# A change to a kernel

A Trainium2 kernel in Tile for eight cores. Each change is traced through the code before it is run; then its result is given, and at the end why.

## The inputs

From the reference program:

~~~python
D_MODEL = 1024
BATCH = 1
SEQ = 2048
DEPTH = 1
HEAD_DIM = 64
SWA_HEADS = 8
SWA_KV_HEADS = 2
SWA_GROUP = SWA_HEADS // SWA_KV_HEADS
WINDOW = 128
ATTN_BLOCK = 128
HG_HEADS = 4
HG_DK = 64
HG_DV = 64
HG_CHUNK = 16
MEM_LEN = 256
MEM_HEADS = 4
N_BUCKETS = 32
MAX_DISTANCE = 128
N_EXPERTS = 16
N_GROUPS = 4
EXPERTS_PER_GROUP = N_EXPERTS // N_GROUPS
TOP_K = 2
D_EXPERT = 512
MOE_BLOCK = 256
LN_EPS = 1e-5
RMS_EPS = 1e-6
ALPHA = (2 * DEPTH) ** 0.25
BETA = (8 * DEPTH) ** -0.25
SPLITS = (SWA_HEADS * HEAD_DIM, SWA_KV_HEADS * HEAD_DIM, SWA_KV_HEADS * HEAD_DIM,
          HG_HEADS * HG_DK, HG_HEADS * HG_DK, HG_HEADS * HG_DV, HG_HEADS * HG_DV,
          MEM_HEADS * HEAD_DIM)
IN_WIDTH = sum(SPLITS)
MIX_WIDTH = SWA_HEADS * HEAD_DIM + HG_HEADS * HG_DV + MEM_HEADS * HEAD_DIM
kernel_name = "hybrid_swa_hgrn2_memory_moe_deepnorm"
_drawn_inputs = setup_float32
def setup_float32(seed: int = 0) -> dict:
    key = jax.random.key(0)
    ks = jax.random.split(key, 20)
    def normal(k, shape, scale):
        return jax.random.normal(k, shape, jnp.float32) * scale
    col_scale = jnp.concatenate([jnp.full((wd,), s, jnp.float32) for wd, s in
                                 zip(SPLITS, (1.0, 1.0, BETA, 1.0, 1.0, BETA, 1.0, 1.0))])
    mem_scale = jnp.concatenate([jnp.ones((MEM_HEADS * HEAD_DIM,), jnp.float32),
                                 jnp.full((MEM_HEADS * HEAD_DIM,), BETA, jnp.float32)])
    return {
        "x": normal(ks[0], (BATCH, SEQ, D_MODEL), 1.0),
        "mem": normal(ks[1], (BATCH, MEM_LEN, D_MODEL), 1.0),
        "w_in": normal(ks[2], (DEPTH, D_MODEL, IN_WIDTH), D_MODEL ** -0.5) * col_scale,
        "b_in": normal(ks[3], (DEPTH, IN_WIDTH), 0.02),
        "w_mem_kv": normal(ks[4], (DEPTH, D_MODEL, 2 * MEM_HEADS * HEAD_DIM), D_MODEL ** -0.5) * mem_scale,
        "attn_sinks": normal(ks[5], (DEPTH, SWA_HEADS), 0.5),
        "rel_bias": normal(ks[6], (N_BUCKETS, SWA_HEADS), 0.5),
        "hgrn_lb_logits": normal(ks[7], (DEPTH, HG_HEADS * HG_DK), 1.0),
        "hgrn_norm": 1.0 + normal(ks[8], (DEPTH, HG_DV), 0.02),
        "w_out": normal(ks[9], (DEPTH, MIX_WIDTH, D_MODEL), MIX_WIDTH ** -0.5 * BETA),
        "ln1_g": 1.0 + normal(ks[10], (DEPTH, D_MODEL), 0.02),
        "ln1_b": normal(ks[11], (DEPTH, D_MODEL), 0.02),
        "w_router": normal(ks[12], (D_MODEL, N_EXPERTS), D_MODEL ** -0.5),
        "router_bias": normal(ks[13], (N_EXPERTS,), 0.01),
        "w_gate": normal(ks[14], (DEPTH, N_EXPERTS, D_MODEL, D_EXPERT), D_MODEL ** -0.5),
        "w_up": normal(ks[15], (DEPTH, N_EXPERTS, D_MODEL, D_EXPERT), D_MODEL ** -0.5),
        "w_down": normal(ks[16], (DEPTH, N_EXPERTS, D_EXPERT, D_MODEL), D_EXPERT ** -0.5 * BETA),
        "ln2_g": 1.0 + normal(ks[17], (DEPTH, D_MODEL), 0.02),
        "ln2_b": normal(ks[18], (DEPTH, D_MODEL), 0.02),
    }
def setup_float32(seed=0):
    import zlib
    import numpy as np
    out = dict(_drawn_inputs(seed))
    spreads = {}
    factors = {'attn_sinks': 8.0, 'hgrn_norm': 5.371, 'ln2_g': 2.879, 'ln2_b': 2.903}
    for name, (base, spread) in spreads.items():
        noise = np.random.default_rng([zlib.crc32(name.encode()), seed]).standard_normal(out[name].shape)
        drawn = base * np.exp(spread * noise) if base else spread * noise
        out[name] = __import__('jax').numpy.asarray(drawn.astype(out[name].dtype))
    for name, factor in factors.items():
        out[name] = (out[name] * factor).astype(out[name].dtype)
    return out
def setup_inputs():
    return {k: jnp.asarray(v).astype(jnp.bfloat16) for k, v in setup_float32(0).items()}
~~~

## The kernel

This version passes the check below. Parts that the changes do not touch are left out, as marked.

~~~python
import math
import ml_dtypes
# ... lines 3 to 8 stand in the diff
AF = mybir.ActivationFunctionType
OP = mybir.AluOpType
AX = mybir.AxisListType
RG = [list(range(8))]
ALPHA = 2.0 ** 0.25
LN_EPS = 1e-5
RMS_EPS = 1e-6
NEG = -1.0e30
CAP = 64
LEVELS = (128, 64, 32, 16)
MESH = ("core_a", "core_b", "hbm")
def input_shard_spec():
    return {
        "w_gate": (None, MESH, None, None),
        "w_up": (None, MESH, None, None),
        "w_down": (None, MESH, None, None),
    }
def _bucket_onehot():
# ... lines 27 to 29 left out
    oh = np.zeros((32, 128), np.float32)
    oh[b, d] = 1.0
    return oh
def _level_masks():
    s = np.arange(128)[:, None]
    t = np.arange(128)[None, :]
    out = []
    for z in LEVELS:
# ... lines 38 to 40 left out
    return np.stack(out, 1).astype(np.uint8)
def _flags():
    f = np.zeros((8, 128, 16), np.float32)
    for c in range(8):
        f[c, :, 0:8] = (np.arange(8) < c)[None, :]
        f[c, :, 8] = NEG if c == 0 else -NEG
    return f
def kernel(tc, ins, outs):
    nc = tc.nc
    out = outs[0]
    bf = ml_dtypes.bfloat16
# ... lines 52 to 58 stand in the diff
    for u in range(12):
        sel[u, u, :] = 1.0
    c_sel = const(sel.astype(bf), "c_sel")
    c_mask = const(_level_masks(), "c_mask")
    c_swap = const(np.roll(np.eye(128, dtype=np.float32), 64, 0).astype(bf), "c_swap")
    c_flags = const(_flags(), "c_flags")
    pid = nc.sync.partition_id()
    f_dram = nc.dram_tensor("f_dram", [8, 16384], BF16)
    from contextlib import ExitStack
    ctx = ExitStack()
    with ctx:
        per = ctx.enter_context(tc.sbuf_pool(name="per", bufs=1))
        psum = ctx.enter_context(tc.psum_pool(name="psum", bufs=8))
        def ps(dt=F32):
            if dt == F32:
                return psum.tile([128, 512], F32, name="ps", tag="ps")
            return psum.tile([128, 1024], BF16, name="psb", tag="ps")
        ev = [0]
        def evac(out_ap, in_ap, scale=None):
            ev[0] += 1
            if ev[0] % 2:
                if scale is None:
                    nc.vector.tensor_copy(out_ap, in_ap)
                else:
                    nc.vector.tensor_scalar(out_ap, in_ap, float(scale), None, OP.mult)
            else:
# ... lines 85 to 91 stand in the diff
        xr = per.tile([128, 3, 1024], BF16, name="xr")
        w_out = per.tile([128, 8, 1024], BF16, name="w_out")
        wg0 = per.tile([128, 8, 512], BF16, name="wg0")
# ... lines 95 to 101 stand in the diff
        iota64 = per.tile([128, 64], F32, name="iota64")
        mix = per.tile([128, 2, 1024], BF16, name="mix")
        nc.scalar.preload_act_table_set("natural_log_exp_and_others")
        nc.vector.memset(ones[:], 1.0)
# ... lines 106 to 115 stand in the diff
        bpad = fr.tile([128, 2048], BF16, name="bpad")
        nc.gpsimd.memset(bpad[:], 0.0)
# ... lines 118 to 163 stand in the diff
            for h in range(4):
                mm(
                    p[:, h * 128 : (h + 1) * 128],
                    lhsT=rel[:, hh * 4 + h : hh * 4 + h + 1].to_broadcast([32, 128]),
                    rhs=oh[:],
# ... lines 169 to 193 stand in the diff
            for k in range(8):
                nc.tensor.transpose(p[:, k * 128 : (k + 1) * 128], xr[:, t, k * 128 : (k + 1) * 128], ident[:])
            evac(xT[:, :, t * 128 : (t + 1) * 128], p[:].rearrange("p (k q) -> p k q", k=8))
        def proj_T(o_ap, lhs, lhs_b, lo, hi):
            mm(o_ap, lhsT=lhs_b, rhs=ones[:, 0 : hi - lo] if hi - lo <= 256 else None, start=True, stop=False)
            for k in range(8):
                mm(o_ap, lhsT=lhs(k), rhs=xT[:, k, lo:hi], start=False, stop=(k == 7))
        def proj_R(o_ap, t, lo, hi):
            mm(o_ap, lhsT=ones[:, 0:128], rhs=bpad[:, lo:hi], start=True, stop=False)
            for k in range(8):
                mm(o_ap, lhsT=xT[:, k, t * 128 : (t + 1) * 128], rhs=w_in[:, k, lo:hi], start=False, stop=(k == 7))
        pf = ps()
        for ct in range(2):
            c0 = 1024 + ct * 128
            proj_T(pf[:, ct * 256 : ct * 256 + 256], lambda k: w_in[:, k, c0 : c0 + 128], bpad[:, c0 : c0 + 128], 128, 384)
# ... lines 209 to 217 left out
        bcum = fr.tile([128, 4, 128], F32, name="bcum")
# ... lines 219 to 224 left out
        kb = fr.tile([128, 4, 128], F32, name="kb")
        nc.vector.tensor_tensor(kb[:], lkk[:].rearrange("p (u t) -> p u t", u=4), bcum[:], OP.subtract)
        pq = ps()
        for ct in range(2):
# ... lines 229 to 232 left out
        nc.scalar.activation(qth[:], pq[:], AF.Tanh, scale=0.5)
        nc.vector.scalar_tensor_tensor(
            qq[:].rearrange("p u t -> p (u t)"), qth[:], 1.0, pq[:], OP.add, OP.mult
# ... lines 236 to 239 left out
        for t in range(2):
            p = ps()
            proj_R(p[:], t + 1, 1280, 1792)
            nc.vector.tensor_copy(vh[:, t, :], p[:, 0:256])
            nc.scalar.activation(gth[:, t, :], p[:, 256:512], AF.Tanh, scale=0.5)
            nc.vector.scalar_tensor_tensor(gs[:, t, :], gth[:, t, :], 1.0, p[:, 256:512], OP.add, OP.mult)
        nc.gpsimd.tensor_tensor(
            gs[:].rearrange("p t (h d) -> p (t h) d", d=64),
            gs[:].rearrange("p t (h d) -> p (t h) d", d=64),
# ... lines 249 to 258 stand in the diff
                fr.tile([128, 512], F32, name="ke", tag="ke", bufs=2),
            )
        for li, z in enumerate(LEVELS):
            h = z // 2
            n = 512 // z
            bv = bcum[:].rearrange("p u (n z) -> p (u n) z", z=z)
            kv = kb[:].rearrange("p u (n z) -> p (u n) z", z=z)
            qv = qq[:].rearrange("p u (n z) -> p (u n) z", z=z)
            ref = bv[:, :, h - 1 : h].to_broadcast([128, n, h])
# ... lines 268 to 270 left out
            nc.vector.tensor_tensor(qev, bv[:, :, h:z], ref, OP.subtract)
            nc.gpsimd.tensor_tensor(kev, kv[:, :, 0:h], ref, OP.add)
            nc.scalar.activation(qev, qev, AF.Exp)
            nc.scalar.activation(
                kl[:, li].rearrange("p u (n z) -> p (u n) z", z=z)[:, :, 0:h], kev, AF.Exp
            )
            nc.vector.tensor_tensor(
                ql[:, li].rearrange("p u (n z) -> p (u n) z", z=z)[:, :, h:z], qev, qv[:, :, h:z], OP.mult
            )
        bv = bcum[:].rearrange("p u (n z) -> p (u n) z", z=8)
        qe, ke = qk_tmp()
        ref = bv[:, :, 3:4].to_broadcast([128, 64, 8])
        nc.vector.tensor_tensor(qe[:].rearrange("p (n z) -> p n z", z=8), bv, ref, OP.subtract)
        nc.gpsimd.tensor_tensor(
            ke[:].rearrange("p (n z) -> p n z", z=8), kb[:].rearrange("p u (n z) -> p (u n) z", z=8), ref, OP.add
        )
        nc.scalar.activation(qe[:], qe[:], AF.Exp)
        nc.scalar.activation(kl[:, 4].rearrange("p u t -> p (u t)"), ke[:], AF.Exp)
        nc.vector.tensor_tensor(
            ql[:, 4].rearrange("p u t -> p (u t)"), qe[:], qq[:].rearrange("p u t -> p (u t)"), OP.mult
        )
        qb = fr.tile([128, 4, 128], BF16, name="qb")
        qe, _ = qk_tmp()
        nc.scalar.activation(qe[:], bcum[:].rearrange("p u t -> p (u t)"), AF.Exp)
# ... lines 295 to 301 stand in the diff
        p = ps(BF16)
        for u in range(4):
            nc.tensor.transpose(p[:, u * 128 : (u + 1) * 128], kp[:, u, :], ident[:])
        kpt = fr.tile([128, 4, 128], BF16, name="kpt")
        nc.vector.tensor_copy(kpt[:], p[:, 0:512].rearrange("p (u k) -> p u k", u=4))
        pu = ps()
        for u in range(4):
            ct, blk = divmod(u, 2)
            mm(pu[:, u * 128 : (u + 1) * 128], lhsT=kpt[:, u, :], rhs=vh[:, blk, ct * 128 : ct * 128 + 128], start=True, stop=True)
        ud = fr.tile([128, 4, 64], F32, name="ud")
        puv = pu[:].rearrange("p (u v) -> p u v", u=4)
        nc.vector.tensor_copy(ud[0:64], puv[0:64, :, 0:64])
        nc.vector.tensor_copy(ud[64:128], puv[64:128, :, 64:128])
        msg = fr.tile([128, 2, 65], F32, name="msg")
        for ct in range(2):
# ... lines 317 to 323 stand in the diff
            inc = cc.remote_dma_broadcast_einops(allmsg[:], msg[:], remote_sem=r, repeat="R p c f -> S p R c f")
            cc.wait_inc(r, inc, acquire=[allmsg[:]])
        dm = fr.tile([128, 8, 2], F32, name="dm")
        fb = flags[:, 0:8].unsqueeze(2).to_broadcast([128, 8, 2])
        nc.vector.scalar_tensor_tensor(dm[:], allmsg[:, :, :, 64], -1.0, fb, OP.add, OP.mult)
        nc.vector.tensor_scalar(dm[:], dm[:], 1.0, None, OP.add)
        for ct in range(2):
            nc.gpsimd.tensor_tensor(
                allmsg[:, :, ct, 0:64], allmsg[:, :, ct, 0:64], flags[:, 0:8].unsqueeze(2).to_broadcast([128, 8, 64]), OP.mult
            )
        sin = fr.tile([128, 2, 2, 64], F32, name="sin")
        for ct in range(2):
            nc.vector.tensor_copy(sin[:, ct, 0, :], allmsg[:, 0, ct, 0:64])
            for rr in range(1, 7):
                nc.vector.scalar_tensor_tensor(
                    sin[:, ct, 0, :], sin[:, ct, 0, :], dm[:, rr, ct : ct + 1], allmsg[:, rr, ct, 0:64], OP.mult, OP.add
                )
# ... lines 341 to 353 stand in the diff
                r0 = par * 64
                for u in range(4):
                    mm(
                        p[:, u * 128 : (u + 1) * 128],
                        lhsT=kl[r0 : r0 + 64, li, u, :],
                        rhs=ql[r0 : r0 + 64, li, u, :],
# ... lines 360 to 370 stand in the diff
        for blk in range(2):
            p = ps()
            for h in range(4):
                ct, par = divmod(h, 2)
                o = p[:, h * 64 : (h + 1) * 64]
                mm(o, lhsT=sc[:, par, ct * 2 + blk, :], rhs=vh[:, blk, h * 64 : (h + 1) * 64], start=True, stop=False)
                mm(
                    o, lhsT=qb[:, ct * 2 + blk, :], rhs=sbd[:, ct * 2 + blk, par * 64 : par * 64 + 64], start=False, stop=True
                )
            nc.scalar.activation(hsq[:, blk, :], p[:, 0:256], AF.Square)
            nc.vector.tensor_reduce(
                hms[:, blk, :], hsq[:, blk, :].rearrange("p (h d) -> p h d", h=4), AX.X, OP.add
            )
            nc.vector.tensor_scalar(hms[:, blk, :], hms[:, blk, :], 4.0 / 64.0, 4.0 * 256.0 * RMS_EPS, OP.mult, OP.add)
            nc.gpsimd.tensor_tensor(hms[:, blk, :], hms[:, blk, :], nhalf[:, 0:4], OP.pow)
            nc.vector.tensor_tensor(
                ho[:, blk, :].rearrange("p (h d) -> p h d", h=4),
                p[:, 0:256].rearrange("p (h d) -> p h d", h=4),
                hms[:, blk, :].unsqueeze(2).to_broadcast([128, 4, 64]),
                OP.mult,
# ... lines 391 to 398 stand in the diff
        mm(p[:, 0:384], lhsT=bpad[:, 512:640], rhs=ones[:], start=True, stop=False)
        for k in range(8):
            mm(p[:, 0:384], lhsT=w_in[:, k, 512:640], rhs=xT[:, k, :], start=False, stop=(k == 7))
        nc.vector.tensor_copy(kTz[0:64, 0, 0, :], p[0:64, 0:384])
        nc.scalar.copy(kTz[64:128, 1, 1, :], p[64:128, 0:384])
        p = ps()
        mm(p[:, 0:384], lhsT=swap[:], rhs=kTz[:, 0, 0, :], start=True, stop=False)
        mm(p[:, 0:384], lhsT=swap[:], rhs=kTz[:, 1, 1, :], start=False, stop=True)
        nc.vector.tensor_copy(kTz[64:128, 0, 1, :], p[64:128, 0:384])
        nc.scalar.copy(kTz[0:64, 1, 0, :], p[0:64, 0:384])
        p = ps()
# ... lines 410 to 412 left out
        for jj in range(2):
            p = ps()
            for j2 in range(2):
                c0 = (jj * 2 + j2) * 128
                proj_T(p[:, j2 * 256 : j2 * 256 + 256], lambda k: w_in[:, k, c0 : c0 + 128], bpad[:, c0 : c0 + 128], 128, 384)
            evac(qT[:, jj * 2 : jj * 2 + 2, :], p[:].rearrange("p (j t) -> p j t", j=2), 0.125)
        mqT = fr.tile([128, 2, 256], BF16, name="mqT")
        p = ps()
        for ct in range(2):
            c0 = 1792 + ct * 128
            proj_T(p[:, ct * 256 : ct * 256 + 256], lambda k: w_in[:, k, c0 : c0 + 128], bpad[:, c0 : c0 + 128], 128, 384)
        evac(mqT[:], p[:].rearrange("p (c t) -> p c t", c=2), 0.125)
        memT = fr.tile([128, 8, 256], BF16, name="memT")
        for t in range(2):
            p = ps(BF16)
# ... lines 428 to 435 stand in the diff
                mm(
                    p[:, ct * 256 : ct * 256 + 256], lhsT=wmem[:, k, ct * 128 : ct * 128 + 128], rhs=memT[:, k, :],
                    start=(k == 0), stop=(k == 7),
                )
        pv = p[:].rearrange("p (c t) -> p c t", c=2)
        mkv = mkz[:].rearrange("p (c two) t -> p two c t", two=2)
        nc.vector.tensor_copy(mkv[0:64, 0], pv[0:64])
        nc.scalar.copy(mkv[64:128, 1], pv[64:128])
        mva = fr.tile([128, 2, 4, 65], BF16, name="mva")
        nc.vector.memset(mva[:], 1.0)
        p = ps()
        for kt in range(2):
            for k in range(8):
                mm(
                    p[:, kt * 256 : kt * 256 + 256], lhsT=memT[:, k, kt * 128 : kt * 128 + 128], rhs=wmem[:, k, 256:512],
# ... lines 451 to 459 stand in the diff
            bp_ = biasp0 if b == 0 else biasp
            for i in range(4):
                p = ps()
                for g in range(2):
                    h = i * 2 + g
                    for kbk in range(2):
                        o = p[:, g * 256 + kbk * 128 : g * 256 + kbk * 128 + 128]
                        mm(
                            o, lhsT=qT[:, i, b * 128 : b * 128 + 128],
                            rhs=kTz[:, i // 2, g, (b + kbk) * 128 : (b + kbk) * 128 + 128], start=True, stop=False,
                        )
                        mm(o, lhsT=(biasc if kbk else bp_)[:, h, :], rhs=ident[:], start=False, stop=True)
# ... lines 472 to 474 left out
            for ct in range(2):
# ... lines 476 to 492 left out
        for b in range(2):
            bp_ = biasp0 if b == 0 else biasp
            for g in range(2):
# ... lines 496 to 516 left out
                pv = p[:, 0:260].rearrange("p (j d) -> p j d", j=4)
# ... lines 518 to 534 left out
        for b in range(2):
            p = ps()
            for h in range(4):
                for kt in range(2):
                    mm(
# ... lines 540 to 542 left out
            pv = p[:, 0:260].rearrange("p (j d) -> p j d", j=4)
            rc = rec[:, b, 8:12]
            nc.vector.reciprocal(rc, pv[:, :, 64])
            nc.vector.tensor_tensor(
                mix[:, b, 768:1024].rearrange("p (j d) -> p j d", j=4), pv[:, :, 0:64],
                rc.unsqueeze(2).to_broadcast([128, 4, 64]), OP.mult,
            )
        fctx.close()
# ... lines 551 to 557 stand in the diff
        wd = [wd0[:], w2[:, 0:4, 1024:2048]]
        load_expert(1, wg[1], wu[1], wd[1])
        for b in range(2):
            p = ps(BF16)
            for k in range(8):
                nc.tensor.transpose(p[:, k * 128 : (k + 1) * 128], mix[:, b, k * 128 : (k + 1) * 128], ident[:])
# ... lines 564 to 586 stand in the diff
                for k in range(8):
                    mm(
# ... lines 589 to 609 stand in the diff
        nc.vector.tensor_tensor(se[:], sg[:], rb[:].unsqueeze(1).to_broadcast([128, 2, 16]), OP.add)
        s4 = se[:].rearrange("p b (g i) -> p (b g) i", i=4)
        hi = bk.tile([128, 8, 2], F32, name="hi")
        lo = bk.tile([128, 8, 2], F32, name="lo")
        nc.vector.tensor_tensor(hi[:], s4[:, :, 0:2], s4[:, :, 2:4], OP.max)
        nc.vector.tensor_tensor(lo[:], s4[:, :, 0:2], s4[:, :, 2:4], OP.min)
        m1 = bk.tile([128, 8], F32, name="m1")
        m2 = bk.tile([128, 8], F32, name="m2")
        t1 = bk.tile([128, 8], F32, name="t1")
        nc.vector.tensor_tensor(m1[:], hi[:, :, 0], hi[:, :, 1], OP.max)
        nc.vector.tensor_tensor(t1[:], hi[:, :, 0], hi[:, :, 1], OP.min)
        nc.vector.tensor_tensor(m2[:], lo[:, :, 0], lo[:, :, 1], OP.max)
        nc.vector.tensor_tensor(m2[:], m2[:], t1[:], OP.max)
        nc.vector.tensor_tensor(t1[:], m1[:], m2[:], OP.add)
        gm = bk.tile([128, 2], F32, name="gm")
# ... lines 625 to 651 left out
        ohd = bk.tile([128, 2, 2, 8, CAP], BF16, name="ohd")
        ohw = bk.tile([128, 2, 2, 4, 8, 16], BF16, name="ohw")
        for b in range(2):
            posv = pos[:, b, :].rearrange("p (s e) -> p e s", e=2)
            gwv = gw[:, b, :].rearrange("p (s e) -> p e s", e=2)
            for el in range(2):
                nc.vector.tensor_tensor(
                    ohd[:, b, el], iota64[:].unsqueeze(1).to_broadcast([128, 8, CAP]),
                    posv[:, el].unsqueeze(2).to_broadcast([128, 8, CAP]), OP.is_equal,
                )
                nc.gpsimd.tensor_tensor(
                    ohw[:, b, el].rearrange("p q s a -> p s q a"), ohd[:, b, el].rearrange("p s (q a) -> p s q a", q=4),
                    gwv[:, el].unsqueeze(2).unsqueeze(3).to_broadcast([128, 8, 4, 16]), OP.mult
                )
        send = [bk.tile([128, 8, 8, CAP], BF16, name=f"send{el}", tag="snd", bufs=2) for el in range(2)]
        recv = [bk.tile([128, 8, 8, CAP], BF16, name=f"recv{el}") for el in range(2)]
        for el in range(2):
            for d in range(8):
# ... lines 670 to 685 stand in the diff
            for el in range(2):
                for bq in range(4):
                    i = el * 4 + bq
                    nc.tensor.transpose(p[:, i * 128 : (i + 1) * 128], ohw[:, b, el, bq].rearrange("p s a -> p (s a)"), ident[:])
            evac(
# ... lines 691 to 697 stand in the diff
            yst = bk.tile([128, 8, 8, CAP], BF16, name=f"ys{el}", tag="snd", bufs=2)
            ysend = yst[:].rearrange("p (q s) d c -> p q (s d c)", q=4)
            for m in range(4):
                pg = ps()
                for k in range(8):
                    mm(pg[:], lhsT=wg[el][:, k, m * 128 : m * 128 + 128], rhs=recv[el][:, :, k, :], start=(k == 0), stop=(k == 7))
                pp = ps()
                for k in range(8):
                    mm(pp[:], lhsT=wu[el][:, k, m * 128 : m * 128 + 128], rhs=recv[el][:, :, k, :], start=(k == 0), stop=(k == 7))
                nc.scalar.activation(sil[:, m % 2, :], pg[:], AF.Silu)
                nc.vector.tensor_tensor(
                    hT[:, el, m].rearrange("p q s a -> p s q a"),
                    sil[:, m % 2, :].rearrange("p (s q a) -> p s q a", s=8, q=4),
                    pp[:].rearrange("p (s q a) -> p s q a", s=8, q=4), OP.mult
                )
            for bq in range(4):
                for n in range(2):
                    p = ps()
                    for m in range(4):
                        mm(
                            p[:], lhsT=hT[:, el, m, bq].rearrange("p s a -> p (s a)"), rhs=wd[el][:, m, n * 512 : n * 512 + 512],
# ... lines 719 to 748 stand in the diff
~~~

## The check

Each version is built for the chip and then run in the instruction-level simulator with its race detector on. The run must end, and the outputs must be finite and agree with the reference within bounds. A version can fail by a data race, a semaphore race, a deadlock, NaN or inf, wrong values, a read of memory that it has not written, or a refusal by the build. The simulator fills memory that was never written with NaN and refuses most reads of bytes that still belong to an earlier tile. Tile gives a tile its slot at its first write; tiles of one tag take their slots in the order in which the code first writes them, while other ready work may be reordered; a deadlock over slots is found when the kernel is built.

## Change 1, to the kernel above

~~~diff
--- before.py
+++ after.py
@@ -3,6 +3,7 @@
 import numpy as np
 import concourse.bass as bass
 from concourse import mybir
+from concourse.replica_groups import get_cc_xor_peer_info
 F32 = mybir.dt.float32
 BF16 = mybir.dt.bfloat16
 U8 = mybir.dt.uint8
@@ -52,7 +53,6 @@
     def const(arr, name):
         return nc.inline_tensor(np.ascontiguousarray(arr), name=name)
     c_ident = const(np.eye(128, dtype=np.float32).astype(bf), "c_ident")
-    c_identf = const(np.eye(128, dtype=np.float32), "c_identf")
     c_oh = const(_bucket_onehot().astype(bf), "c_oh")
     c_tri = const(np.triu(np.ones((128, 128), np.float32), 1).astype(bf), "c_tri")
     sel = np.zeros((128, 12, 128), np.float32)
@@ -85,7 +85,6 @@
                 nc.scalar.activation(out_ap, in_ap, AF.Copy, scale=1.0 if scale is None else float(scale))
         mm = nc.tensor.matmul
         ident = per.tile([128, 128], BF16, name="ident")
-        identf = per.tile([128, 128], F32, name="identf")
         tri = per.tile([128, 128], BF16, name="tri")
         ones = per.tile([128, 384], BF16, name="ones")
         flags = per.tile([128, 16], F32, name="flags")
@@ -95,7 +94,6 @@
         wu0 = per.tile([128, 8, 512], BF16, name="wu0")
         wd0 = per.tile([128, 4, 1024], BF16, name="wd0")
         lnp = per.tile([128, 4, 1024], BF16, name="lnp")
-        wr = per.tile([128, 8, 16], F32, name="wr")
         wrb = per.tile([128, 8, 16], BF16, name="wrb")
         rb = per.tile([128, 16], BF16, name="rb")
         nhalf = per.tile([128, 8], F32, name="nhalf")
@@ -106,10 +104,10 @@
         nc.vector.memset(nhalf[:], -0.5)
         nc.gpsimd.iota(iota64[:], [[1, 64]], base=0, channel_multiplier=0, allow_small_or_imprecise_dtypes=True)
         x = ins["x"]
-        nc.sync.dma_start(out=ident[:], in_=c_ident[:, :])
-        nc.sync.dma_start(out=xr[:, 1, :], in_=x[0, bass.ds(pid * 256, 128), :])
-        nc.sync.dma_start(out=xr[:, 2, :], in_=x[0, bass.ds(pid * 256 + 128, 128), :])
-        nc.sync.dma_start(out=xr[:, 0, :], in_=x[0, bass.ds(((pid + 7) % 8) * 256 + 128, 128), :])
+        ld = nc.sync.dma_start
+        ld(out=ident[:], in_=c_ident[:, :])
+        ld(out=xr[:, 1, :], in_=x[0, bass.ds(pid * 256, 128), :])
+        ld(out=xr[:, 2, :], in_=x[0, bass.ds(pid * 256 + 128, 128), :])
         fctx = ExitStack()
         fr = fctx.enter_context(tc.sbuf_pool(name="front", bufs=1))
         w_in = per.tile([128, 8, 2048], BF16, name="w_in", tag="w_in")
@@ -118,46 +116,62 @@
         nc.gpsimd.dma_start(out=bpad[0:1, :], in_=ins["b_in"][0:1, :])
         w_in_d = ins["w_in"][0, :, :].rearrange("(k p) c -> p k c", p=128)
         def load_win(lo, hi):
-            nc.sync.dma_start(out=w_in[:, :, lo:hi], in_=w_in_d[:, :, lo:hi])
+            ld(out=w_in[:, :, lo:hi], in_=w_in_d[:, :, lo:hi])
         load_win(1024, 1280)
+        oh = fr.tile([32, 128], BF16, name="oh")
+        ld(out=oh[:], in_=c_oh[:, :])
+        rel = fr.tile([32, 8], BF16, name="rel")
+        ld(out=rel[:], in_=ins["rel_bias"][:, :])
         load_win(768, 1024)
-        nc.sync.dma_start(out=flags[:], in_=c_flags[bass.ds(pid, 1), :, :].rearrange("o p c -> (o p) c"))
+        ld(out=xr[:, 0, :], in_=x[0, bass.ds(((pid + 7) % 8) * 256 + 128, 128), :])
+        ld(out=flags[:], in_=c_flags[bass.ds(pid, 1), :, :].rearrange("o p c -> (o p) c"))
         load_win(1280, 1792)
+        nw = fr.tile([128, 64], BF16, name="nw")
+        ld(out=nw[:], in_=ins["hgrn_norm"][0:1, :].to_broadcast([128, 64]))
         load_win(512, 768)
+        swap = fr.tile([128, 128], BF16, name="swap")
+        ld(out=swap[:], in_=c_swap[:, :])
         load_win(0, 512)
+        masks = fr.tile([128, 5, 128], U8, name="masks")
+        ld(out=masks[:], in_=c_mask[:, :, :])
+        sink = fr.tile([128, 8], BF16, name="sink")
+        ld(out=sink[:], in_=ins["attn_sinks"][0:1, :].to_broadcast([128, 8]))
         load_win(1792, 2048)
         memr = fr.tile([128, 2, 1024], BF16, name="memr")
-        nc.sync.dma_start(out=memr[:], in_=ins["mem"][0, :, :].rearrange("(t p) d -> p t d", p=128))
+        ld(out=memr[:], in_=ins["mem"][0, :, :].rearrange("(t p) d -> p t d", p=128))
         wmem = fr.tile([128, 8, 512], BF16, name="wmem")
-        nc.sync.dma_start(out=wmem[:], in_=ins["w_mem_kv"][0, :, :].rearrange("(k p) c -> p k c", p=128))
-        oh = fr.tile([32, 128], BF16, name="oh")
-        nc.scalar.dma_start(out=oh[:], in_=c_oh[:, :])
-        rel = fr.tile([32, 8], BF16, name="rel")
-        nc.scalar.dma_start(out=rel[:], in_=ins["rel_bias"][:, :])
+        ld(out=wmem[:], in_=ins["w_mem_kv"][0, :, :].rearrange("(k p) c -> p k c", p=128))
         selt = fr.tile([128, 12, 128], BF16, name="selt")
-        nc.scalar.dma_start(out=selt[:], in_=c_sel[:, :, :])
-        masks = fr.tile([128, 5, 128], U8, name="masks")
-        nc.scalar.dma_start(out=masks[:], in_=c_mask[:, :, :])
-        sink = fr.tile([128, 8], BF16, name="sink")
-        nc.scalar.dma_start(out=sink[:], in_=ins["attn_sinks"][0:1, :].to_broadcast([128, 8]))
-        nw = fr.tile([128, 64], BF16, name="nw")
-        nc.scalar.dma_start(out=nw[:], in_=ins["hgrn_norm"][0:1, :].to_broadcast([128, 64]))
-        nc.scalar.dma_start(out=tri[:], in_=c_tri[:, :])
-        swap = fr.tile([128, 128], BF16, name="swap")
-        nc.scalar.dma_start(out=swap[:], in_=c_swap[:, :])
-        nc.scalar.dma_start(out=identf[:], in_=c_identf[:, :])
-        nc.sync.dma_start(out=w_out[:], in_=ins["w_out"][0, :, :].rearrange("(k p) c -> p k c", p=128))
+        ld(out=selt[:], in_=c_sel[:, :, :])
+        ld(out=w_out[:], in_=ins["w_out"][0, :, :].rearrange("(k p) c -> p k c", p=128))
+        lnr = per.tile([128, 128], BF16, name="lnr")
+        nc.gpsimd.memset(lnr[:], 0.0)
+        ld(out=lnr[0:8, :], in_=ins["ln1_g"][0, :].rearrange("(k c) -> k c", c=128))
+        ld(out=lnr[8:16, :], in_=ins["ln1_b"][0, :].rearrange("(k c) -> k c", c=128))
+        ld(out=wrb[:], in_=ins["w_router"][:, :].rearrange("(k p) e -> p k e", p=128))
+        ld(out=rb[:], in_=ins["router_bias"][:].rearrange("(o e) -> o e", o=1).to_broadcast([128, 16]))
+        ld(out=tri[:], in_=c_tri[:, :])
+        def load_expert(e, g, u, d):
+            ld(out=g, in_=ins["w_gate"][0, e].rearrange("(k p) c -> p k c", p=128))
+            ld(out=u, in_=ins["w_up"][0, e].rearrange("(k p) c -> p k c", p=128))
+            ld(out=d, in_=ins["w_down"][0, e].rearrange("(k p) c -> p k c", p=128))
+        load_expert(0, wg0[:], wu0[:], wd0[:])
         for i, nm_ in enumerate(("ln1_g", "ln1_b", "ln2_g", "ln2_b")):
-            nc.sync.dma_start(out=lnp[:, i, :], in_=ins[nm_][0:1, :].to_broadcast([128, 1024]))
-        nc.scalar.dma_start(out=wrb[:], in_=ins["w_router"][:, :].rearrange("(k p) e -> p k e", p=128))
-        nc.scalar.dma_start(
-            out=rb[:], in_=ins["router_bias"][:].rearrange("(o e) -> o e", o=1).to_broadcast([128, 16])
-        )
-        def load_expert(e, g, u, d):
-            nc.sync.dma_start(out=g, in_=ins["w_gate"][0, e].rearrange("(k p) c -> p k c", p=128))
-            nc.sync.dma_start(out=u, in_=ins["w_up"][0, e].rearrange("(k p) c -> p k c", p=128))
-            nc.sync.dma_start(out=d, in_=ins["w_down"][0, e].rearrange("(k p) c -> p k c", p=128))
-        load_expert(0, wg0[:], wu0[:], wd0[:])
+            ld(out=lnp[:, i, :], in_=ins[nm_][0:1, :].to_broadcast([128, 1024]))
+        ql = fr.tile([128, 5, 4, 128], BF16, name="ql")
+        kl = fr.tile([128, 5, 4, 128], BF16, name="kl")
+        nc.gpsimd.memset(ql[:], 0.0)
+        nc.gpsimd.memset(kl[:], 0.0)
+        kTz = fr.tile([128, 2, 2, 384], BF16, name="kTz")
+        nc.gpsimd.memset(kTz[:], 0.0)
+        sbd = fr.tile([128, 4, 128], BF16, name="sbd")
+        nc.gpsimd.memset(sbd[:], 0.0)
+        sc = fr.tile([128, 2, 4, 128], BF16, name="sc")
+        nc.gpsimd.memset(sc[:], 0.0)
+        mkz = fr.tile([128, 4, 256], BF16, name="mkz")
+        nc.gpsimd.memset(mkz[:], 0.0)
+        nmb = fr.tile([128, 2, 128], BF16, name="nmb")
+        nc.gpsimd.memset(nmb[:], 0.0)
         tb = fr.tile([128, 8, 128], BF16, name="tb")
         for hh in range(2):
             p = ps()
@@ -169,25 +183,13 @@
                     start=True,
                     stop=True,
                 )
-            nc.vector.tensor_copy(tb[:, hh * 4 : hh * 4 + 4, :], p[:].rearrange("p (h q) -> p h q", h=4))
-        nc.scalar.dma_start(out=f_dram[:, :].rearrange("h (p j) -> p h j", p=128), in_=tb[:])
+            nc.scalar.copy(tb[:, hh * 4 : hh * 4 + 4, :], p[:].rearrange("p (h q) -> p h q", h=4))
+        nc.gpsimd.dma_start(out=f_dram[:, :].rearrange("h (p j) -> p h j", p=128), in_=tb[:])
         circ = fr.tile([128, 8, 128], BF16, name="circ")
-        nc.scalar.dma_start(
+        nc.gpsimd.dma_start(
             out=circ[:],
             in_=bass.AP(f_dram, 0, [[127, 128], [16384, 8], [1, 128]]),
         )
-        biasc = fr.tile([128, 8, 128], BF16, name="biasc")
-        biasp = fr.tile([128, 8, 128], BF16, name="biasp")
-        biasp0 = fr.tile([128, 8, 128], BF16, name="biasp0")
-        nc.gpsimd.affine_select(
-            out=biasc[:], in_=circ[:], pattern=[[0, 8], [1, 128]], compare_op=OP.is_ge, fill=NEG, base=0,
-            channel_multiplier=-1,
-        )
-        nc.gpsimd.affine_select(
-            out=biasp[:], in_=circ[:], pattern=[[0, 8], [-1, 128]], compare_op=OP.is_gt, fill=NEG, base=0,
-            channel_multiplier=1,
-        )
-        nc.vector.tensor_scalar(biasp0[:], biasp[:], flags[:, 8:9], None, OP.min)
         xT = fr.tile([128, 8, 384], BF16, name="xT")
         for t in (1, 2, 0):
             p = ps(BF16)
@@ -249,10 +251,6 @@
             nw[:].unsqueeze(1).to_broadcast([128, 8, 64]),
             OP.mult,
         )
-        ql = fr.tile([128, 5, 4, 128], BF16, name="ql")
-        kl = fr.tile([128, 5, 4, 128], BF16, name="kl")
-        nc.gpsimd.memset(ql[:], 0.0)
-        nc.gpsimd.memset(kl[:], 0.0)
         def qk_tmp():
             return (
                 fr.tile([128, 512], F32, name="qe", tag="qe", bufs=2),
@@ -295,7 +293,7 @@
         nc.vector.tensor_tensor(qb[:].rearrange("p u t -> p (u t)"), qe[:], qq[:].rearrange("p u t -> p (u t)"), OP.mult)
         kpe = fr.tile([128, 4, 128], F32, name="kpe", tag="t2", bufs=3)
         kp = fr.tile([128, 4, 128], BF16, name="kp")
-        nc.gpsimd.tensor_tensor(kpe[:], kb[:], bcum[:, :, 127:128].to_broadcast([128, 4, 128]), OP.add)
+        kpe_done = nc.gpsimd.tensor_tensor(kpe[:], kb[:], bcum[:, :, 127:128].to_broadcast([128, 4, 128]), OP.add)
         nc.scalar.activation(kp[:], kpe[:], AF.Exp)
         dd = fr.tile([128, 4], F32, name="dd")
         nc.scalar.activation(dd[:], bcum[:, :, 127], AF.Exp)
@@ -317,7 +315,7 @@
             nc.vector.scalar_tensor_tensor(
                 msg[:, ct, 0:64], ud[:, ct * 2, :], dd[:, ct * 2 + 1 : ct * 2 + 2], ud[:, ct * 2 + 1, :], OP.mult, OP.add
             )
-            nc.vector.tensor_tensor(msg[:, ct, 64:65], dd[:, ct * 2 : ct * 2 + 1], dd[:, ct * 2 + 1 : ct * 2 + 2], OP.mult)
+            msg_done = nc.vector.tensor_tensor(msg[:, ct, 64:65], dd[:, ct * 2 : ct * 2 + 1], dd[:, ct * 2 + 1 : ct * 2 + 2], OP.mult)
         allmsg = fr.tile([128, 8, 2, 65], F32, name="allmsg")
         with tc.collective(replica_groups=RG, shared_outs=[allmsg[:]], sems=1) as cc:
             (r,) = cc.sems
@@ -341,13 +339,9 @@
             nc.vector.scalar_tensor_tensor(
                 sin[:, ct, 1, :], sin[:, ct, 0, :], dd[:, ct * 2 : ct * 2 + 1], ud[:, ct * 2, :], OP.mult, OP.add
             )
-        sbd = fr.tile([128, 4, 128], BF16, name="sbd")
-        nc.gpsimd.memset(sbd[:], 0.0)
         sinv = sin[:].rearrange("p c b v -> p (c b) v")
         nc.vector.tensor_copy(sbd[0:64, :, 0:64], sinv[0:64])
         nc.vector.tensor_copy(sbd[64:128, :, 64:128], sinv[64:128])
-        sc = fr.tile([128, 2, 4, 128], BF16, name="sc")
-        nc.gpsimd.memset(sc[:], 0.0)
         for li in range(5):
             for par in range(2):
                 p = ps()
@@ -360,11 +354,13 @@
                         start=True,
                         stop=True,
                     )
-                nc.vector.copy_predicated(
-                    sc[:, par],
-                    masks[:, li, :].unsqueeze(1).to_broadcast([128, 4, 128]),
-                    p[:].rearrange("p (u t) -> p u t", u=4),
-                )
+                pv = p[:].rearrange("p (u t) -> p u t", u=4)
+                if li < 2:
+                    z = LEVELS[li]
+                    for o in range(0, 128, z):
+                        nc.scalar.copy(sc[o : o + z // 2, par, :, o + z // 2 : o + z], pv[o : o + z // 2, :, o + z // 2 : o + z])
+                else:
+                    nc.vector.copy_predicated(sc[:, par], masks[:, li, :].unsqueeze(1).to_broadcast([128, 4, 128]), pv)
         hsq = fr.tile([128, 2, 256], F32, name="hsq", tag="t2", bufs=3)
         hms = fr.tile([128, 2, 4], F32, name="hms")
         ho = fr.tile([128, 2, 256], F32, name="ho", tag="t2", bufs=3)
@@ -391,8 +387,6 @@
             )
             nc.vector.tensor_tensor(mix[:, blk, 512:768], ho[:, blk, :], gs[:, blk, :], OP.mult)
         qT = fr.tile([128, 4, 256], BF16, name="qT")
-        kTz = fr.tile([128, 2, 2, 384], BF16, name="kTz")
-        nc.gpsimd.memset(kTz[:], 0.0)
         vaug = fr.tile([128, 3, 2, 65], BF16, name="vaug")
         nc.vector.memset(vaug[:], 1.0)
         p = ps()
@@ -428,8 +422,6 @@
             for k in range(8):
                 nc.tensor.transpose(p[:, k * 128 : (k + 1) * 128], memr[:, t, k * 128 : (k + 1) * 128], ident[:])
             evac(memT[:, :, t * 128 : (t + 1) * 128], p[:].rearrange("p (k q) -> p k q", k=8))
-        mkz = fr.tile([128, 4, 256], BF16, name="mkz")
-        nc.gpsimd.memset(mkz[:], 0.0)
         p = ps()
         for ct in range(2):
             for k in range(8):
@@ -451,9 +443,21 @@
                     start=(k == 0), stop=(k == 7),
                 )
         nc.vector.tensor_copy(mva[:, :, :, 0:64], p[:].rearrange("p (t h d) -> p t h d", t=2, h=4))
+        biasc = fr.tile([128, 8, 128], BF16, name="biasc")
+        biasp = fr.tile([128, 8, 128], BF16, name="biasp")
+        biasp0 = fr.tile([128, 8, 128], BF16, name="biasp0")
+        with tc.issue_after(kpe_done.ins):
+            nc.gpsimd.affine_select(
+                out=biasc[:], in_=circ[:], pattern=[[0, 8], [1, 128]], compare_op=OP.is_ge, fill=NEG, base=0,
+                channel_multiplier=-1,
+            )
+            nc.gpsimd.affine_select(
+                out=biasp[:], in_=circ[:], pattern=[[0, 8], [-1, 128]], compare_op=OP.is_gt, fill=NEG, base=0,
+                channel_multiplier=1,
+            )
+        with tc.issue_after(msg_done.ins):
+            nc.vector.tensor_scalar(biasp0[:], biasp[:], flags[:, 8:9], None, OP.min)
         mx = fr.tile([128, 2, 12], F32, name="mx")
-        nmb = fr.tile([128, 2, 128], BF16, name="nmb")
-        nc.gpsimd.memset(nmb[:], 0.0)
         esk = fr.tile([128, 2, 8], F32, name="esk")
         nmT = fr.tile([128, 2, 128], BF16, name="nmT")
         for b in range(2):
@@ -551,7 +555,6 @@
         bk = ctx.enter_context(tc.sbuf_pool(name="back", bufs=1))
         mixT = bk.tile([128, 8, 256], BF16, name="mixT")
         x1 = bk.tile([128, 2, 1024], F32, name="x1")
-        x1b = bk.tile([128, 2, 1024], BF16, name="x1b")
         w2 = per.tile([128, 8, 2048], BF16, name="w2", tag="w_in")
         wg = [wg0[:], w2[:, :, 0:512]]
         wu = [wu0[:], w2[:, :, 512:1024]]
@@ -564,23 +567,35 @@
             evac(mixT[:, :, b * 128 : (b + 1) * 128], p[:].rearrange("p (k q) -> p k q", k=8))
         res = bk.tile([128, 2, 1024], F32, name="res")
         st = bk.tile([128, 2, 2, 6], F32, name="st")
-        ag = bk.tile([128, 2, 2], F32, name="ag")
-        def layer_norm(b, resid, psums, gi, o_f32, o_b16):
+        ag = bk.tile([128, 2, 3], F32, name="ag")
+        def ln_stats(b, resid, psums):
             for n in range(2):
                 nc.vector.scalar_tensor_tensor(
                     res[:, b, n * 512 : n * 512 + 512], resid[:, n * 512 : n * 512 + 512], ALPHA, psums[n][:], OP.mult, OP.add
                 )
                 nc.vector.bn_stats(st[:, b, n, :], res[:, b, n * 512 : n * 512 + 512])
-            nc.vector.bn_aggr(ag[:, b, :], st[:, b])
+            nc.vector.bn_aggr(ag[:, b, 0:2], st[:, b])
             nc.vector.tensor_scalar(ag[:, b, 1:2], ag[:, b, 1:2], LN_EPS, None, OP.add)
             nc.gpsimd.tensor_tensor(ag[:, b, 1:2], ag[:, b, 1:2], nhalf[:, 0:1], OP.pow)
-            nc.vector.tensor_scalar(res[:, b, :], res[:, b, :], ag[:, b, 0:1], ag[:, b, 1:2], OP.subtract, OP.mult)
-            nc.vector.tensor_tensor(res[:, b, :], res[:, b, :], lnp[:, gi, :], OP.mult)
-            if o_f32 is not None:
-                nc.vector.tensor_tensor(o_f32, res[:, b, :], lnp[:, gi + 1, :], OP.add)
-                nc.scalar.copy(o_b16, o_f32)
-            else:
-                nc.vector.tensor_tensor(o_b16, res[:, b, :], lnp[:, gi + 1, :], OP.add)
+        gb = bk.tile([128, 16], F32, name="gb")
+        gbb = bk.tile([128, 16], BF16, name="gbb")
+        p = ps(BF16)
+        nc.tensor.transpose(p[:, 0:128], lnr[:], ident[:])
+        nc.vector.tensor_copy(gb[:], p[:, 0:16])
+        nc.vector.tensor_copy(gbb[:], p[:, 0:16])
+        wrf = bk.tile([128, 8, 16], F32, name="wrf")
+        wr2 = bk.tile([128, 8, 32], BF16, name="wr2")
+        nc.vector.tensor_tensor(wrf[:], wrb[:], gb[:, 0:8].unsqueeze(2).to_broadcast([128, 8, 16]), OP.mult)
+        nc.vector.tensor_copy(wr2[:, :, 0:16], wrf[:])
+        nc.vector.tensor_tensor(wr2[:, :, 16:32], wrf[:], wr2[:, :, 0:16], OP.subtract)
+        brow = bk.tile([128, 16], F32, name="brow")
+        p = ps()
+        for k in range(8):
+            mm(p[:, 0:16], lhsT=gbb[:, 8 + k : 9 + k].to_broadcast([128, 128]), rhs=wrb[:, k, :], start=(k == 0), stop=(k == 7))
+        nc.vector.tensor_copy(brow[:], p[:, 0:16])
+        zb = bk.tile([128, 2, 1024], BF16, name="zb")
+        zT = bk.tile([128, 2, 8, 128], BF16, name="zT")
+        lg = bk.tile([128, 2, 16], F32, name="lg")
         for b in range(2):
             pn = [ps(), ps()]
             for n in range(2):
@@ -589,21 +604,26 @@
                         pn[n][:], lhsT=mixT[:, k, b * 128 : b * 128 + 128], rhs=w_out[:, k, n * 512 : n * 512 + 512],
                         start=(k == 0), stop=(k == 7),
                     )
-            layer_norm(b, xr[:, 1 + b, :], pn, 0, x1[:, b, :], x1b[:, b, :])
-        nc.vector.tensor_copy(wr[:], wrb[:])
-        x1T = bk.tile([128, 2, 8, 128], F32, name="x1T")
-        lg = bk.tile([128, 2, 16], F32, name="lg")
-        for b in range(2):
-            for hf in range(2):
-                p = ps()
-                for k in range(4):
-                    kk = hf * 4 + k
-                    nc.tensor.transpose(p[:, k * 128 : (k + 1) * 128], x1[:, b, kk * 128 : (kk + 1) * 128], identf[:])
-                evac(x1T[:, b, hf * 4 : hf * 4 + 4, :], p[:].rearrange("p (k q) -> p k q", k=4))
+            ln_stats(b, xr[:, 1 + b, :], pn)
+            nc.vector.scalar_tensor_tensor(ag[:, b, 2:3], ag[:, b, 0:1], -1.0, ag[:, b, 1:2], OP.mult, OP.mult)
+            nc.vector.tensor_scalar(
+                zb[:, b, 0:512], res[:, b, 0:512], ag[:, b, 1:2], ag[:, b, 2:3], OP.mult, OP.add
+            )
+            nc.scalar.activation(
+                zb[:, b, 512:1024], res[:, b, 512:1024], AF.Identity, scale=ag[:, b, 1:2], bias=ag[:, b, 2:3]
+            )
+            p = ps(BF16)
+            for k in range(8):
+                nc.tensor.transpose(p[:, k * 128 : (k + 1) * 128], zb[:, b, k * 128 : (k + 1) * 128], ident[:])
+            pv = p[:].rearrange("p (k q) -> p k q", k=8)
+            nc.vector.tensor_copy(zT[:, b, 0:4, :], pv[:, 0:4])
+            nc.scalar.copy(zT[:, b, 4:8, :], pv[:, 4:8])
             p = ps()
             for k in range(8):
-                mm(p[:, 0:16], lhsT=x1T[:, b, k, :], rhs=wr[:, k, :], start=(k == 0), stop=(k == 7))
-            nc.scalar.activation(lg[:, b, :], p[:, 0:16], AF.Tanh, scale=0.5)
+                mm(p[:, 0:32], lhsT=zT[:, b, k, :], rhs=wr2[:, k, :], start=(k == 0), stop=(k == 7))
+            nc.vector.tensor_tensor(lg[:, b, :], p[:, 0:16], brow[:], OP.add)
+            nc.vector.tensor_tensor(lg[:, b, :], lg[:, b, :], p[:, 16:32], OP.add)
+            nc.scalar.activation(lg[:, b, :], lg[:, b, :], AF.Tanh, scale=0.5)
         sg = bk.tile([128, 2, 16], F32, name="sg")
         se = bk.tile([128, 2, 16], F32, name="se")
         nc.vector.tensor_scalar(sg[:], lg[:], 0.5, 0.5, OP.mult, OP.add)
@@ -670,16 +690,27 @@
                 p = ps()
                 for b in range(2):
                     mm(
-                        p[:], lhsT=x1b[:, b, d * 128 : d * 128 + 128], rhs=ohd[:, b, el].rearrange("p s c -> p (s c)"),
+                        p[:], lhsT=zb[:, b, d * 128 : d * 128 + 128], rhs=ohd[:, b, el].rearrange("p s c -> p (s c)"),
                         start=(b == 0), stop=(b == 1),
                     )
-                evac(send[el][:, :, d, :], p[:].rearrange("p (s c) -> p s c", s=8))
+                pv = p[:].rearrange("p (s c) -> p s c", s=8)
+                if d % 2:
+                    nc.scalar.activation(
+                        send[el][:, :, d, :], pv, AF.Identity, scale=gb[:, d : d + 1], bias=gb[:, 8 + d : 9 + d]
+                    )
+                else:
+                    nc.vector.tensor_scalar(
+                        send[el][:, :, d, :], pv, gb[:, d : d + 1], gb[:, 8 + d : 9 + d], OP.mult, OP.add
+                    )
             with tc.collective(replica_groups=RG, shared_outs=[recv[el][:]], sems=1) as cc:
                 (r,) = cc.sems
                 inc = cc.remote_dma_broadcast_einops(
                     recv[el][:], send[el][:], remote_sem=r, rearrange="R p S d c -> S p R d c"
                 )
                 cc.wait_inc(r, inc, acquire=[recv[el][:]])
+        for b in range(2):
+            nc.gpsimd.tensor_tensor(x1[:, b, :], zb[:, b, :], lnp[:, 0, :], OP.mult)
+            nc.gpsimd.tensor_tensor(x1[:, b, :], x1[:, b, :], lnp[:, 1, :], OP.add)
         comb = bk.tile([128, 2, 4, 256], BF16, name="comb")
         for b in range(2):
             p = ps(BF16)
@@ -691,7 +722,7 @@
                 comb[:, :, :, b * 128 : b * 128 + 128].rearrange("p e q t -> p (e q) t"),
                 p[:].rearrange("p (i t) -> p i t", i=8),
             )
-        yrecv = [bk.tile([128, 4, 1024], BF16, name=f"yrecv{el}") for el in range(2)]
+        yrecv = [[bk.tile([128, 2, 1024], BF16, name=f"yrecv{el}{hq}") for hq in range(2)] for el in range(2)]
         hT = bk.tile([128, 2, 4, 4, 8, 16], BF16, name="hT")
         sil = bk.tile([128, 2, 512], F32, name="sil")
         for el in range(2):
@@ -719,30 +750,54 @@
                             start=(m == 0), stop=(m == 3),
                         )
                     evac(ysend[:, bq, n * 512 : n * 512 + 512], p[:])
-            with tc.collective(replica_groups=RG, shared_outs=[yrecv[el][:]], sems=1) as cc:
-                (r,) = cc.sems
-                inc = cc.remote_dma_broadcast_einops(
-                    yrecv[el][:], ysend, remote_sem=r, rearrange="R (S a) b c -> S (R a) b c"
-                )
-                cc.wait_inc(r, inc, acquire=[yrecv[el][:]])
+            for hq in range(2):
+                yr = yrecv[el][hq]
+                with tc.collective(replica_groups=RG, shared_outs=[yr[:]], sems=1) as cc:
+                    (r,) = cc.sems
+                    inc = cc.remote_dma_broadcast_einops(
+                        yr[:], ysend[:, hq * 2 : hq * 2 + 2, :], remote_sem=r, rearrange="R (S a) b c -> S (R a) b c"
+                    )
+                    cc.wait_inc(r, inc, acquire=[yr[:]])
         ob = bk.tile([128, 2, 1024], BF16, name="ob")
-        for b in range(2):
-            pn = [ps(), ps()]
-            for n in range(2):
-                for el in range(2):
-                    for bq in range(4):
-                        i = el * 4 + bq
-                        mm(
-                            pn[n][:], lhsT=comb[:, el, bq, b * 128 : b * 128 + 128],
-                            rhs=yrecv[el][:, bq, n * 512 : n * 512 + 512], start=(i == 0), stop=(i == 7),
+        fin = per.tile([128, 2, 8, 1024], BF16, name="fin", tag="w_in")
+        pn = [[ps(), ps()], [ps(), ps()]]
+        for el in range(2):
+            for hq in range(2):
+                for b in range(2):
+                    for n in range(2):
+                        for b2 in range(2):
+                            bq = hq * 2 + b2
+                            i = el * 4 + bq
+                            mm(
+                                pn[b][n][:], lhsT=comb[:, el, bq, b * 128 : b * 128 + 128],
+                                rhs=yrecv[el][hq][:, b2, n * 512 : n * 512 + 512], start=(i == 0), stop=(i == 7),
+                            )
+        with tc.collective(replica_groups=RG, shared_outs=[fin[:]], sems=2) as cc:
+            for b in range(2):
+                ln_stats(b, x1[:, b, :], pn[b])
+                nc.vector.tensor_scalar(ag[:, b, 0:1], ag[:, b, 0:1], -1.0, None, OP.mult)
+                for lo in (0, 512):
+                    t = res[:, b, lo : lo + 512]
+                    nc.vector.scalar_tensor_tensor(t, t, ag[:, b, 0:1], lnp[:, 2, lo : lo + 512], OP.add, OP.mult)
+                    nc.vector.scalar_tensor_tensor(
+                        ob[:, b, lo : lo + 512], t, ag[:, b, 1:2], lnp[:, 3, lo : lo + 512], OP.mult, OP.add
+                    )
+                r = cc.sems[b]
+                for arm in tc.SwitchCoreId([mybir.EngineType.Pool], n=128):
+                    rank = arm.logical % 8
+                    if rank:
+                        to = get_cc_xor_peer_info(arm.logical, rank)
+                        cc.remote_dma(
+                            fin[:, b, rank, :], ob[:, b, :], remote_sem=r, pid=to.peer_pid,
+                            routing_id=to.peer_routing_id, dma_engine_mask=to.peer_dma_mask,
                         )
-            layer_norm(b, x1[:, b, :], pn, 2, None, ob[:, b, :])
-        fin_ = per.tile([128, 8, 2048], BF16, name="fin", tag="w_in")
-        fin = fin_[:].rearrange("p r (b c) -> p r b c", b=2)
-        with tc.collective(replica_groups=RG, shared_outs=[fin], sems=1) as cc:
-            (r,) = cc.sems
-            inc = cc.remote_dma_broadcast_einops(fin, ob[:], remote_sem=r, repeat="R p b c -> S p R b c")
-            cc.wait_inc(r, inc, acquire=[fin])
-        nc.sync.dma_start(
-            out=out[0, :, :].rearrange("(t p) c -> p t c", p=128), in_=fin.rearrange("p r b c -> p (r b) c")
-        )
+                    else:
+                        if b == 0:
+                            cc.wait_entry_barrier(synchronizes=[fin[:]])
+                        inc = 0
+                        for rr in range(1, 8):
+                            inc += bin(get_cc_xor_peer_info(arm.logical + rr, rr).peer_dma_mask).count("1")
+                        cc.wait_inc(r, inc, acquire=[fin[:, b]])
+                ov = out[0, :, :].rearrange("(r t p) c -> t p r c", p=128, t=2)[b]
+                nc.sync.dma_start(out=ov[:, 0, :], in_=ob[:, b, :])
+                nc.sync.dma_start(out=ov[:, 1:8, :], in_=fin[:, b, 1:8, :])
~~~

### Trace

1. Hunks in order.
   - Import of `get_cc_xor_peer_info`; `identf`, `wr` and `c_identf` go.
   - Loads are reordered and moved to the sync queue through `ld`. New `lnr` [128,128]. Memsets of `ql, kl, kTz, sbd, sc, mkz, nmb` are hoisted.
   - `tb` is evacuated on ScalarE; the `f_dram` store and load go to the gpsimd queue.
   - The bias masks move late, under `issue_after`.
   - `sc` levels 0 and 1 use `nc.scalar.copy`.
   - LN1 becomes `ln_stats` plus `zb, zT, gb, gbb, wr2, brow`; the send applies gamma and beta.
   - `x1` is rebuilt on gpsimd.
   - `yrecv` splits into four tiles; `pn` becomes four banks; `fin` becomes [128,2,8,1024] with a gather to rank 0.

2. Are hoisted tiles zeroed before use? `nc.gpsimd.memset(ql[:], 0.0)` and its six siblings name the tiles that are later written in parts, and each tile has its own bufs=1 slot. Tile orders each later partial write and read behind the memset. `lnr` is zeroed whole, then rows 0:8 and 8:16 are loaded, so all 128 rows are defined for the transpose.

3. `f_dram`: `in_=tb[:]` stores, then `circ` loads with steps 127, 16384 and 1. The highest index in a head is 127·127+127 = 16256, below 16384. Two DMAs on one queue are not ordered by completion, as the Trainium skill says on DMA; the order needs a completion wait. Tile generates the waits from the accesses, and both DMAs name the same handle `f_dram`, so the edge is visible to it.

4. `issue_after(kpe_done.ins)`: both affine_selects are on gpsimd, as `kpe_done` is; `biasp0` and `msg_done` are both on vector. Can a cycle form? `kpe` needs `kb` and `bcum`; `msg` needs `ud` and `dd`. None needs a bias tile. The readers of the bias tiles, the score matmuls, are traced later. No cycle.

5. `sc` copies. li=0: z=128, o=0, rows 0:64, columns 64:128. li=1: z=64, o=0 gives rows 0:32, columns 32:64; o=64 gives rows 64:96, columns 96:128. Partition starts 0, 0 and 64 are at quadrant boundaries. `lhsT=kl` puts s on partitions and `rhs=ql` puts t on columns; kl fills first halves and ql second halves. Rectangle by rectangle, this is the same-block first-half to second-half region. The rest of the mask body is left out; likely it marks the same region. PSUM is read only, and `sc` is SBUF.

6. LN1 algebra. `ag[2] = mean·(-1)·rstd`, so `zb = res·rstd - mean·rstd`. The two halves, 0:512 on vector and 512:1024 on scalar, cover 1024 columns. The transpose of `lnr` gives column k = g[k·128+c] and column 8+k = beta, so `gb[:, d]` and `gb[:, 8+d]` fit chunk d. The router is `z·(g·w)` split into hi and lo, plus `brow = beta·w`: `p[:, 0:16] + brow + p[:, 16:32]`. Each tensor_tensor has one PSUM input. Every bf16 transpose writes a BF16 tile.

7. Do the roundings matter? `zb` is bf16 before the router, where f32 was used. A relative error near 2^-9 gives logit errors near 0.001, so a few near-tied tokens of 2048 may flip an expert. Most rows keep their choice; the bound of the check is not printed. A modest risk, left open. `x1` from bf16 `zb` costs about bf16 accuracy.

8. Send: beta now also lands in empty capacity slots. Does it leak? `ohw` is zero where `ohd` is zero, so `comb` gives those rows weight 0, and the values are finite. Closed by the `OP.mult` with `gwv`.

9. Space. Removed per partition: identf 512, wr 512, x1b 4096 and x1T 8192 bytes. Added: lnr 256, zb 4096, zT 4096, wrf 512, wr2 512 and some small tiles. The sum falls. `yrecv` stays at 2·8 KiB, `fin` at 32 KiB in tag `w_in`.

10. `yrecv`: `ysend[:, hq*2:hq*2+2, :]` is [128,2,1024], the shape of `yr`. The final matmuls: for pn[b][n], i runs 0,1 (hq 0), 2,3, then 4..7; start only at i=0, stop at i=7. Four groups are open at once, each in its own bank, so no `first_mm` clears another's bits. Four slots of eight are held, and the expert tiles of the tag are written before them in the code. No slot cycle.

11. Final gather, rank 1 and rank 7: `get_cc_xor_peer_info(logical, rank)` gives logical xor rank, which is the group's rank 0, and writes `fin[:, b, rank, :]`. Rank 0 waits on `cc.sems[b]` for the sum of the seven mask popcounts, computed from the same (logical+rr, rr) arguments the senders use. The two blocks have separate semaphores, so b=1 cannot meet b=0's wait. Rank 0 calls `wait_entry_barrier(synchronizes=[fin[:]])` once. How `cc.remote_dma` meets the barrier in a sender's arm is not printed.

12. Does Pool block itself? On rank 0 the b=0 wait precedes the gpsimd pow of b=1. The b=0 senders need only their own `ob[:, 0]` and the barrier, not rank 0's b=1 work. It ends.

13. The store runs on every core: `in_=fin[:, b, 1:8, :]`. On rank 0, ranks 1 to 7 are filled, and slot 0 is replaced by `ob`. On ranks 1 to 7 nobody writes `fin`, so the store reads what `w2` and `w_in` left. Is that a refused read? `fin` is in `shared_outs` of the collective on every core, so as far as the trace goes it has an owner and a producer there; the bytes were written earlier and hold finite weights. Their `out` is not the full answer, so the version depends on rank 0's `out` being the one compared. The printed lines do not decide either point.

14. LN2: `(t - mean)·g`, then `·rstd + b`, is the same function. `ov` = (r t p)[b] puts core r, block b, row p at r·256 + b·128 + p, matching `x[pid*256 + ...]`.

15. Weighing: the riskiest new access is the read of `fin` on ranks 1 to 7, closed only as far as `shared_outs=[fin[:]]` makes it a collective output on each core; next is the bf16 router input. Ordering, slots, shapes and algebra hold elsewhere. The forecast is a pass, with an unwritten read as the main alternative.

Verdict before the run: it passes the check (chance of passing: 62 in 100).

### Result

The version read memory that it had not written, or went out of bounds.

~~~text
concourse.bass_interp.WorkerFailure: Worker process crashed during simulation: 3 (exit code 1), 4 (exit code 1), 5 (exit code 1), 6 (exit code 1), 7 (exit code 1), 8 (exit code 1)
Worker 3 raised RuntimeError: Attempt to read data for sbuf tensor fin_1609 (id: 139) accessed memory that's potentially conflicting with
- w2_1025 (line 558, id: 97)
(The other workers' errors are in this exception's `raised`, and on stderr.)
~~~

## Trying a fix

Step 13 names the read: `fin[:, b, 1:8, :]` is stored on every core, but ranks 1 to 7 receive nothing. The message's `fin_1609` there still covers bytes of `w2_1025`. Only rank 0's arm may store those slots; a Pool DMA fits its Pool-only switch.

~~~diff
--- before.py
+++ after.py
@@ -783,4 +783,5 @@
                         ob[:, b, lo : lo + 512], t, ag[:, b, 1:2], lnp[:, 3, lo : lo + 512], OP.mult, OP.add
                     )
+                ov = out[0, :, :].rearrange("(r t p) c -> t p r c", p=128, t=2)[b]
                 r = cc.sems[b]
                 for arm in tc.SwitchCoreId([mybir.EngineType.Pool], n=128):
@@ -799,5 +800,4 @@
                             inc += bin(get_cc_xor_peer_info(arm.logical + rr, rr).peer_dma_mask).count("1")
                         cc.wait_inc(r, inc, acquire=[fin[:, b]])
-                ov = out[0, :, :].rearrange("(r t p) c -> t p r c", p=128, t=2)[b]
+                        nc.gpsimd.dma_start(out=ov[:, 1:8, :], in_=fin[:, b, 1:8, :])
                 nc.sync.dma_start(out=ov[:, 0, :], in_=ob[:, b, :])
-                nc.sync.dma_start(out=ov[:, 1:8, :], in_=fin[:, b, 1:8, :])
~~~

Ranks 1 to 7 no longer read `fin`. On rank 0 the store waits for the arm's announced count and reads only the seven received slots. Pool may now stop in block 0's arm, but the peers' block 0 sends do not need rank 0's block 1. The risks are a plain DMA inside an arm of this switch, a check that compares every core's `out`, and the bf16 router input. Chance of passing: 69 in 100.

The patched version passed the check.

The run bears out step 13's fault, and the patch cures it: a core that receives nothing no longer reads `fin`; the patched version was not run on a chip. On rank 0 the block 0 store now stands in Pool's order, so the block 1 `OP.pow` can be held until block 0's arrivals. `nc.sync.dma_start(out=ov[:, 0, :], in_=ob[:, b, :])` still puts every core's own block in rank 0's rows of that core's `out`; only on rank 0 is that the right place.

## Why change 1 failed

The rule is the stated check's: most reads of bytes that still belong to an earlier tile are refused, this store's among them, even when the bytes are finite. Before the change the final collective was a broadcast to all cores, written `repeat="R p b c -> S p R b c"`, so each core's `fin` was filled before its own store.

On a chip the seven other cores would store stale weights into rows 256 to 2047 of their `out`. Whether that spoils the result depends on which core's `out` counts, which the printed lines do not say.

The trace in hindsight. Step 13 found the exact place and then excused it: "`fin` is in `shared_outs` of the collective on every core, so as far as the trace goes it has an owner and a producer there". That was assumed: `shared_outs` writes nothing. Its last sentence is also false for the read: the stated check refuses most reads of bytes that still belong to an earlier tile, this store's among them, and step 13 itself says that nobody writes `fin` there. Step 15 repeated the excuse.

Step 12's conclusion stands, but it treats the block 0 wait as one in which Pool stands: `cc.wait_inc` executes nothing on Pool by default, so in the failing version it cannot hold rank 0's later pow. In the patched version the Pool store can hold it, and the run still ends, since the peers' block 0 sends need nothing of rank 0's block 1.

Step 7's rounding doubt is settled only for this input: the patched version keeps the bf16 router input.

To carry over. When a broadcast to every core becomes a gather to one core, check on every other core that each later read of the receive tile has a writer there; listing a tile in `shared_outs` is not a write, and bytes of a reused slot still belong to the earlier tile until something writes the new one.
